# A change to a kernel

A Trainium2 kernel in Tile for eight cores. Each change is traced through the code before it is run; then its result is given, and at the end why.

## The inputs

From the reference program:

~~~python
D_MODEL = 1024
BATCH = 1
SEQ = 512
DEPTH = 2
N_MIXERS = 2
DN_HEADS = 8
DN_HEAD_DIM = 128
DN_INNER = DN_HEADS * DN_HEAD_DIM
DN_CONV = 4
DN_CHUNK = 64
DN_IN_COLS = 4 * DN_INNER + 2 * DN_HEADS
CV_WIDTH = 31
MEM_LEN = 256
XA_HEADS = 4
XA_HEAD_DIM = D_MODEL // XA_HEADS
D_FF = 4 * D_MODEL
N_DN_LAYERS = (DEPTH + 1) // 2
N_CV_LAYERS = DEPTH // 2
RMS_EPS = 1e-6
LN_EPS = 1e-5
kernel_name = "hybrid_deltanet_conformer_xattn_trunk"
~~~

The reference program's inputs, by name, type and shape, before any split over the cores:

~~~text
x: bfloat16 [1, 512, 1024]
mem: bfloat16 [1, 256, 1024]
dn_norm: bfloat16 [1, 1024]
dn_w_in: bfloat16 [1, 1024, 4112]
dn_w_conv: bfloat16 [1, 4, 3072]
dn_a_log: bfloat16 [1, 8]
dn_dt_bias: bfloat16 [1, 8]
dn_out_norm: bfloat16 [1, 128]
dn_w_out: bfloat16 [1, 1024, 1024]
cv_norm: bfloat16 [1, 1024]
cv_w_pw1: bfloat16 [1, 1024, 2048]
cv_b_pw1: bfloat16 [1, 2048]
cv_w_dw: bfloat16 [1, 31, 1024]
cv_b_dw: bfloat16 [1, 1024]
cv_ln_g: bfloat16 [1, 1024]
cv_ln_b: bfloat16 [1, 1024]
cv_w_pw2: bfloat16 [1, 1024, 1024]
cv_b_pw2: bfloat16 [1, 1024]
xa_norm: bfloat16 [2, 1024]
xa_mem_norm: bfloat16 [2, 1024]
xa_w_q: bfloat16 [2, 1024, 1024]
xa_w_kv: bfloat16 [2, 1024, 2048]
xa_w_o: bfloat16 [2, 1024, 1024]
mlp_norm: bfloat16 [2, 1024]
mlp_w_up: bfloat16 [2, 1024, 4096]
mlp_w_down: bfloat16 [2, 4096, 1024]
final_norm: bfloat16 [1024]
~~~

## The kernel

This version passes the check below.

~~~python
from concourse import bass, mybir
F16 = mybir.dt.float16
BF = mybir.dt.bfloat16
F32 = mybir.dt.float32
F32R = mybir.dt.float32r
AF = mybir.ActivationFunctionType
OP = mybir.AluOpType
AX = mybir.AxisListType
GROUPS = [list(range(8))]
C8 = ("core_a", "core_b", "hbm")
P = 128
def input_shard_spec():
    return {
        "dn_a_log": (None, C8),
        "dn_dt_bias": (None, C8),
        "dn_w_out": (None, None, C8),
        "cv_norm": (None, C8),
        "cv_w_dw": (None, None, C8),
        "cv_b_dw": (None, C8),
        "cv_ln_g": (None, C8),
        "cv_ln_b": (None, C8),
        "cv_w_pw2": (None, None, C8),
        "cv_b_pw2": (None, C8),
        "xa_w_o": (None, None, C8),
        "mlp_norm": (None, C8),
        "mlp_w_up": (None, None, C8),
        "mlp_w_down": (None, None, C8),
        "final_norm": (C8,),
    }
def kernel(tc, ins, outs):
    nc = tc.nc
    out = outs[0]
    V, G, T = nc.vector, nc.gpsimd, nc.tensor
    class Act:
        def __init__(self):
            self.load, self.seen = None, []
        def _dep(self, a, b):
            tc.add_manual_dep(a.ins, b.ins.name, mybir.DependencyInfo(mybir.DependencyClass.NoSync, mybir.DependencyReason.DATA), reason="table order")
        def preload(self, name):
            i = nc.scalar.preload_act_table_set(name)
            for s in self.seen:
                self._dep(i, s)
            self.load, self.seen = i, []
        def activation(self, *a, **k):
            i = nc.scalar.activation(*a, **k)
            if a[2] in (AF.Ln, AF.Exp, AF.Silu, AF.Tanh):
                self._dep(i, self.load)
                self.seen.append(i)
            return i
        def copy(self, *a, **k):
            return nc.scalar.copy(*a, **k)
    A = Act()
    A.preload("natural_log_exp_and_others")
    pid = nc.partition_id()
    head = pid // 2
    MM = 0.131
    XCH = 3.0
    import contextlib
    es = contextlib.ExitStack()
    with es:
        W = es.enter_context(tc.sbuf_pool(name="W", bufs=1))
        R = es.enter_context(tc.sbuf_pool(name="R", bufs=2))
        R1 = es.enter_context(tc.sbuf_pool(name="R1", bufs=1))
        X = es.enter_context(tc.sbuf_pool(name="X", bufs=1))
        TF = es.enter_context(tc.sbuf_pool(name="TF", bufs=12))
        TH = es.enter_context(tc.sbuf_pool(name="TH", bufs=4))
        PP = es.enter_context(tc.psum_pool(name="PP", bufs=8))
        EN = mybir.EngineType
        es.enter_context(tc.manual_schedule(engines={EN.SP}))
        KB = 1024
        def ps(shape=(P, 512), dt=F32):
            return PP.tile(list(shape), dt, name="ps")
        def tf():
            return TF.tile([P, 256], F32, name="tf")
        def th(dt):
            return TH.tile([P, 256], dt, name="th")
        def hxt(h):
            return R.tile([P, 2080], F16, name=f"hx{h}")
        def rx8(t):
            return t[:, 0:2048].rearrange("p (r f) -> p r f", r=8)
        def bc(ap, n):
            return ap.unsqueeze(1).broadcast_to([ap.shape[0], n, ap.shape[1]])
        def kp(ap):
            return ap.rearrange("(k p) f -> p k f", p=P)
        def w(shape, dt, name):
            return W.tile(shape, dt, name=name)
        d = w
        def sl(t):
            return slice(t * P, (t + 1) * P)
        HS = [slice(0, 256), slice(256, 512)]
        dma = nc.sync.dma_start
        xr = X.tile([P, 4, 1024], BF, name="xr", offset=0)
        xh = X.tile([P, 8, 512], F16, name="xh", offset=8 * KB)
        win = X.tile([P, 4, 8, P], BF, name="win", offset=16 * KB)
        memr = X.tile([P, 2, 1024], BF, name="memr", offset=24 * KB)
        rows = w([P, P], BF, "rows")
        rows2 = w([P, P], BF, "rows2")
        V.memset(rows[:], 0.0)
        V.memset(rows2[:], 0.0)
        rp = {}
        cnt = [0, 0]
        def row(which, name, ap, n):
            c = cnt[which]
            rp[name] = (which, c)
            dma(out=(rows, rows2)[which][c:c + n, :], in_=ap)
            cnt[which] += n
        def r128(ap):
            return ap.rearrange("l (k p) -> (l k) p", p=P)
        wba = w([P, 8, 2], BF, "wba")
        sc2 = w([P, 2], BF, "sc2")
        w_in = ins["dn_w_in"][0]
        def load_x(t):
            dma(out=xr[:, t, :], in_=ins["x"][0, t * P:(t + 1) * P, :])
        def load_in(j):
            dma(out=win[:, j], in_=kp(w_in[:, bass.ds(pid * P + 1024 * j, P)]))
        load_x(0)
        row(0, "dng", r128(ins["dn_norm"][:, :]), 8)
        load_x(1)
        for j in (1, 0):
            row(0, f"conv{j}", ins["dn_w_conv"][0, :, bass.ds(pid * P + 1024 * j, P)], 4)
        load_in(1)
        row(0, "conv2", ins["dn_w_conv"][0, :, bass.ds(pid * P + 2048, P)], 4)
        for j in range(2):
            dma(out=wba[:, :, j:j + 1], in_=kp(w_in[:, bass.ds(pid + 4096 + 8 * j, 1)]))
        load_x(2)
        dma(out=sc2[:, 0:1], in_=ins["dn_dt_bias"][0:1, 0:1].broadcast_to([P, 1]))
        load_x(3)
        dma(out=sc2[:, 1:2], in_=ins["dn_a_log"][0:1, 0:1].broadcast_to([P, 1]))
        load_in(2)
        row(1, "dno", ins["dn_out_norm"][:, :], 1)
        row(1, "xag", r128(ins["xa_norm"][:, :]), 16)
        row(1, "memg", r128(ins["xa_mem_norm"][:, :]), 16)
        load_in(0)
        row(1, "mlpg", ins["mlp_norm"][:, :], 2)
        row(1, "cvg", ins["cv_norm"][:, :], 1)
        row(1, "b1a", ins["cv_b_pw1"][0:1, bass.ds(pid * P, P)], 1)
        load_in(3)
        row(1, "b1g", ins["cv_b_pw1"][0:1, bass.ds(pid * P + 1024, P)], 1)
        row(1, "dw", ins["cv_w_dw"][0], 31)
        row(1, "bdw", ins["cv_b_dw"][:, :], 1)
        dma(out=memr[:], in_=ins["mem"][0].rearrange("(t p) f -> p t f", p=P))
        row(1, "lng", ins["cv_ln_g"][:, :], 1)
        row(1, "lnb", ins["cv_ln_b"][:, :], 1)
        row(1, "b2", ins["cv_b_pw2"][:, :], 1)
        wkv, wq, wo, wup, wdn = {}, {}, {}, {}, {}
        def load_xa(l):
            wkv[l] = w([P, 2, 8, 256], BF, "wkv")
            for j in range(2):
                dma(out=wkv[l][:, j], in_=kp(ins["xa_w_kv"][l][:, bass.ds(head * 256 + 1024 * j, 256)]))
                if j == 0:
                    wq[l] = w([P, 8, 256], BF, "wq")
                    dma(out=wq[l][:], in_=kp(ins["xa_w_q"][l][:, bass.ds(head * 256, 256)]))
        def load_o(l, **at):
            wo[l] = (X if at else W).tile([P, 8, P], BF, name=f"wo{l}", **at)
            dma(out=wo[l][:], in_=kp(ins["xa_w_o"][l]))
        def load_mlp(l, *at):
            wup[l] = X.tile([P, 8, 512], BF, name=f"wup{l}", offset=at[0]) if at else w([P, 8, 512], BF, f"wup{l}")
            dma(out=wup[l][:], in_=kp(ins["mlp_w_up"][l]))
            wdn[l] = X.tile([P, 8, 512], BF, name=f"wdn{l}", offset=at[1]) if at else w([P, 8, 512], BF, f"wdn{l}")
            dma(out=wdn[l][:], in_=ins["mlp_w_down"][l].rearrange("(r p m) f -> p r (m f)", p=P, m=4))
        load_xa(0)
        xc = w([P, 4, P], BF, "xc")
        dma(out=xc[:], in_=ins["x"][0, :, bass.ds(pid * P, P)].rearrange("(t p) f -> p t f", p=P))
        wout = w([P, 8, P], BF, "wout")
        dma(out=wout[:], in_=kp(ins["dn_w_out"][0]))
        load_o(0)
        load_mlp(0)
        fnb = w([P, P], BF, "fnb")
        dma(out=fnb[:], in_=ins["final_norm"][:].unsqueeze(0).broadcast_to([P, P]))
        def blockdiag(tile, b):
            G.memset(tile[:], 1.0)
            n = P // b
            t3 = tile[:].rearrange("p (n b) -> p n b", b=b)
            G.affine_select(out=t3, in_=t3, pattern=[[-b, n], [0, b]], compare_op=OP.is_ge, fill=0.0, base=0, channel_multiplier=1)
            G.affine_select(out=t3, in_=t3, pattern=[[b, n], [0, b]], compare_op=OP.is_ge, fill=0.0, base=b - 1, channel_multiplier=-1)
        idb = w([P, P], BF, "idb")
        G.memset(idb[:], 1.0)
        G.affine_select(out=idb[:], in_=idb[:], pattern=[[-1, P]], compare_op=OP.is_equal, fill=0.0, base=0, channel_multiplier=1)
        id16 = w([P, P], F16, "id16")
        V.tensor_copy(out=id16[:], in_=idb[:])
        idf = w([P, P], F32, "idf")
        V.tensor_copy(out=idf[:], in_=idb[:])
        onesb = w([P, P], BF, "onesb")
        V.memset(onesb[:], 1.0)
        onesf = w([P, P], F32, "onesf")
        V.memset(onesf[:], 1.0)
        onesk = w([8, P], F32R, "onesk")
        V.tensor_scalar(out=onesk[:], in0=onesf[0:8, :], scalar1=1.0 / 1024, scalar2=None, op0=OP.mult)
        onesr = w([8, P], F32R, "onesr")
        V.tensor_copy(out=onesr[:], in_=onesf[0:8, :])
        cst = w([P, 4], F32, "cst")
        V.memset(cst[:, 0:1], 1e-6)
        V.memset(cst[:, 1:2], 1e-5)
        V.memset(cst[:, 2:3], -2.772588722239781)
        V.memset(cst[:, 3:4], -0.5 * 4.852030263919617)
        e6, e5, ln16, qsc = (cst[:, i:i + 1] for i in range(4))
        triu = d([P, P], F32, "triu")
        G.memset(triu[:], 1.0)
        G.affine_select(out=triu[:], in_=triu[:], pattern=[[1, P]], compare_op=OP.is_ge, fill=0.0, base=0, channel_multiplier=-1)
        madd = d([P, P], F32, "madd")
        G.memset(madd[:], 0.0)
        G.affine_select(out=madd[:], in_=madd[:], pattern=[[1, P]], compare_op=OP.is_ge, fill=-1e30, base=0, channel_multiplier=-1)
        lvl = {}
        prev = id16
        for b in (2, 4, 8, 16, 32, 64, 128):
            bd = d([P, P], F16, f"bd{b}")
            if b < 128:
                blockdiag(bd, b)
            else:
                G.memset(bd[:], 1.0)
            m = d([P, P], F16, f"lv{b}")
            G.tensor_tensor(out=m[:], in0=bd[:], in1=prev[:], op=OP.subtract)
            lvl[b // 2] = m
            prev = bd
        upad = w([P, 32 + 512], F16, "upad")
        V.memset(upad[:, 0:32], 0.0)
        pre = [d([P, 516], F16, f"pre{j}") for j in range(3)]
        for j in range(3):
            V.memset(pre[j][:, 0:4], 0.0)
        vpar = nc.vector.partition_id() % 2
        ppar = nc.tensor.partition_id() % 2
        prms = []
        def params(rw_):
            pt = ps((P, P), BF)
            T.transpose(pt[:, :], rw_[:, :], idb[:])
            prm = w([P, P], F32, f"prm{len(prms)}")
            V.tensor_copy(out=prm[:], in_=pt[:])
            prms.append(prm)
        def col(name, i=0, n=1):
            which, c = rp[name]
            return prms[which][:, c + i:c + i + n]
        scf = w([P, 2], F32, "scf")
        nal = d([P, 1], F32, "nal")
        hres = w([P, 512], F32, "hres")
        cdiag = d([P, 12, P], BF, "cdiag")
        ddiag = w([P, 31, P], BF, "ddiag")
        dn = [{}, {}]
        at = [28 * KB]
        def y(shape, dt, name):
            n = shape[1] * (4 if dt == F32 else 2)
            t = X.tile(shape, dt, name=name, offset=at[0])
            at[0] += n
            return t
        def t2(h, dt, name):
            dn[h][name] = y([P, 256], dt, f"{name}{h}")
            return dn[h][name]
        def v2(ap):
            return ap[:].rearrange("p (t f) -> p t f", f=P)
        def xpart(h):
            ssx = d([P, 2], F32, f"ssx{h}")
            for i in range(2):
                t = 2 * h + i
                pk = ps((P, 1024), BF)
                for k in range(8):
                    T.transpose(pk[:, sl(k)], xr[:, t, sl(k)], idb[:])
                if t == 0:
                    params(rows)
                jk = R1.tile([P, 4, 256], F16, name="jk")
                if t != 1:
                    A.activation(jk[:], xr[:, t, :].rearrange("p (a b) -> p a b", a=4), AF.Square, accum_out=ssx[:, i:i + 1])
                else:
                    V.scalar_tensor_tensor(out=jk[:], in0=xr[:, t, :].rearrange("p (a b) -> p a b", a=4), scalar=1.0, in1=xr[:, t, :].rearrange("p (a b) -> p a b", a=4), op0=OP.mult, op1=OP.mult, accum_out=ssx[:, i:i + 1])
                V.tensor_tensor(out=xh[:, 0:5, sl(t)], in0=pk[:, 0:640].rearrange("p (k f) -> p k f", f=P), in1=col("dng", 0, 5).unsqueeze(2).broadcast_to([P, 5, P]), op=OP.mult)
                for k in range(5, 8):
                    A.activation(xh[:, k, sl(t)], pk[:, sl(k)], AF.Copy, scale=col("dng", k))
                yield 0.7, 0.8
            psx = ps((P, 256))
            for i in range(2):
                T.matmul(psx[:, sl(i)], lhsT=ssx[:, i:i + 1].broadcast_to([P, P]), rhs=idf[:], start=True, stop=True)
            rx = t2(h, F32, "rx")
            A.activation(rx[:], psx[:], AF.Ln, bias=e6, scale=1.0 / 1024)
            A.activation(rx[:], rx[:], AF.Exp, scale=-0.5)
            rxc = d([P, 2], F32, f"rxc{h}")
            A.activation(rxc[:], ssx[:], AF.Ln, bias=e6, scale=1.0 / 1024)
            A.activation(rxc[:], rxc[:], AF.Exp, scale=-0.5)
            dn[h]["rxc"] = rxc
            yield 0.5, 0.5, f"x{h}"
        def proj_in(h, j):
            pj = ps((P, 256))
            for k in range(8):
                T.matmul(pj[:], lhsT=win[:, j, k, :], rhs=xh[:, k, HS[h]], start=(k == 0), stop=(k == 7))
            return pj
        def conv_silu(h, j, nm, dt):
            pj = proj_in(h, j)
            if h == 0:
                for i in range(4):
                    V.tensor_scalar(out=cdiag[:, 4 * j + i, :], in0=idb[:], scalar1=col(f"conv{j}", i), scalar2=None, op0=OP.mult)
            V.tensor_tensor(out=pre[j][:, 4 + 256 * h:260 + 256 * h], in0=pj[:], in1=dn[h]["rx"][:], op=OP.mult)
            yield 8 * MM, 0.7
            pc = ps((P, 256))
            for i in range(4):
                T.matmul(pc[:], lhsT=cdiag[:, 4 * j + i, :], rhs=pre[j][:, 1 + i + 256 * h:257 + i + 256 * h], start=(i == 0), stop=(i == 3))
            yield 4 * MM, 0.2
            sg = tf()
            V.tensor_scalar(out=sg[:], in0=pc[:], scalar1=-40.0, scalar2=None, op0=OP.max)
            sigm(sg)
            o = dn[h][nm] = tf() if dt == F32 else t2(h, dt, nm)
            V.tensor_tensor(out=o[:], in0=pc[:], in1=sg[:], op=OP.mult)
            yield 0, 2.2
        def sigm(sg):
            A.activation(sg[:], sg[:], AF.Exp, scale=-1.0)
            A.activation(sg[:], sg[:], AF.Ln, bias=1.0)
            A.activation(sg[:], sg[:], AF.Exp, scale=-1.0)
        def l2(h, nm, bias, E):
            src = dn[h][nm]
            sq = th(BF)
            A.activation(sq[:], src[:], AF.Square)
            yield 0, 0.4
            p = ps((P, 256))
            T.matmul(p[:], lhsT=onesb[:], rhs=sq[:], start=True, stop=True)
            r = tf()
            A.activation(r[:], p[:], AF.Ln, bias=e6)
            if bias is None:
                A.activation(r[:], r[:], AF.Exp, scale=-0.5)
            else:
                A.activation(r[:], r[:], AF.Exp, scale=-0.5, bias=bias)
            n = t2(h, F16, nm + "n")
            E.tensor_tensor(out=n[:], in0=src[:], in1=r[:], op=OP.mult)
            yield MM, 1.3
        def gates(h):
            D_ = dn[h]
            yield f"x{h}"
            if h == 0:
                V.tensor_copy(out=scf[:], in_=sc2[:])
                A.activation(nal[:], scf[:, 1:2], AF.Exp)
            pab = ps((P, 2, 2))
            for i in range(2):
                for k in range(8):
                    T.matmul(pab[:, i, :], lhsT=xh[:, k, sl(2 * h + i)], rhs=wba[:, k, :], start=(k == 0), stop=(k == 7))
            ab = d([P, 2, 2], F32, f"ab{h}")
            V.tensor_tensor(out=ab[:], in0=pab[:], in1=D_["rxc"][:].unsqueeze(2).broadcast_to([P, 2, 2]), op=OP.mult)
            sp, sp2, g_, ncol = (d([P, 2], F32, f"{n}{h}") for n in ("sp", "sp2", "g_", "ncol"))
            beta = d([P, 2], F32, f"beta{h}")
            A.activation(sp[:], ab[:, :, 1], AF.Abs, bias=scf[:, 0:1])
            V.tensor_scalar(out=beta[:], in0=ab[:, :, 0], scalar1=-80.0, scalar2=None, op0=OP.max)
            A.activation(sp[:], sp[:], AF.Exp, scale=-1.0)
            A.activation(sp[:], sp[:], AF.Ln, bias=1.0)
            A.activation(beta[:], beta[:], AF.Exp, scale=-1.0)
            V.tensor_scalar(out=sp2[:], in0=ab[:, :, 1], scalar1=scf[:, 0:1], scalar2=0.0, op0=OP.add, op1=OP.max)
            V.tensor_tensor(out=sp[:], in0=sp[:], in1=sp2[:], op=OP.add)
            V.tensor_scalar(out=g_[:], in0=sp[:], scalar1=nal[:], scalar2=-1.0, op0=OP.mult, op1=OP.mult)
            V.tensor_scalar(out=beta[:], in0=beta[:], scalar1=1.0, scalar2=None, op0=OP.add)
            V.reciprocal(out=beta[:], in_=beta[:])
            yield 0.8, 2.0
            pgb = ps((P, 256))
            for i in range(2):
                T.matmul(pgb[:, sl(i)], lhsT=g_[:, i:i + 1].broadcast_to([P, P]), rhs=triu[:], start=True, stop=True)
            pgc = ps((P, 2))
            T.matmul(pgc[:], lhsT=triu[:], rhs=g_[:], start=True, stop=True)
            pbb = ps((P, 256))
            for i in range(2):
                T.matmul(pbb[:, sl(i)], lhsT=beta[:, i:i + 1].broadcast_to([P, P]), rhs=idf[:], start=True, stop=True)
            V.tensor_scalar(out=ncol[:], in0=pgc[:], scalar1=-1.0, scalar2=None, op0=OP.mult)
            E_ = tf()
            V.tensor_tensor(out=v2(E_), in0=v2(pgb), in1=bc(madd[:], 2), op=OP.add)
            dT = t2(h, F16, "dT")
            for i in range(2):
                A.activation(dT[:, sl(i)], E_[:, sl(i)], AF.Exp, bias=ncol[:, i:i + 1])
            dTb = t2(h, F16, "dTb")
            V.scalar_tensor_tensor(out=dTb[:], in0=pbb[:], scalar=-1.0, in1=dT[:], op0=OP.mult, op1=OP.mult)
            egc = t2(h, F32, "egc")
            A.activation(egc[:], pgb[:], AF.Exp)
            eg = d([P, 6], F32, f"eg{h}")
            A.activation(eg[:, 0:2], ncol[:], AF.Exp, scale=-1.0)
            V.tensor_tensor(out=eg[:, 2:4], in0=v2(pgb)[:, :, 127], in1=ncol[:], op=OP.add)
            A.activation(eg[:, 2:4], eg[:, 2:4], AF.Exp)
            V.scalar_tensor_tensor(out=eg[:, 4:6], in0=eg[:, 0:2], scalar=-1.0, in1=beta[:], op0=OP.mult, op1=OP.mult)
            D_["eg"], D_["beta"] = eg, beta
            yield 1.4, 1.2, f"g{h}"
        def qside(h):
            yield f"x{h}"
            yield from conv_silu(h, 0, "q", F32)
            yield from l2(h, "q", qsc, G)
            yield f"kn{h}"
            qd = t2(h, F16, "qd")
            G.tensor_tensor(out=qd[:], in0=dn[h]["qn"][:], in1=dn[h]["egc"][:], op=OP.mult)
            pai = ps((P, 256))
            for i in range(2):
                T.matmul(pai[:, sl(i)], lhsT=dn[h]["kn"][:, sl(i)], rhs=dn[h]["qn"][:, sl(i)], start=True, stop=True)
            ai = t2(h, F16, "ai")
            V.tensor_tensor(out=ai[:], in0=pai[:], in1=dn[h]["dT"][:], op=OP.mult)
            yield 0.2, 0.6, f"q{h}"
        def kside(h):
            yield f"kn{h}"
            yield f"g{h}"
            eg = dn[h]["eg"]
            pkt = ps((P, 256), F16)
            for i in range(2):
                T.transpose(pkt[:, sl(i)], dn[h]["kn"][:, sl(i)], id16[:])
            kgT, kdT = t2(h, F16, "kgT"), t2(h, F16, "kdT")
            for i in range(2):
                A.activation(kgT[:, sl(i)], pkt[:, sl(i)], AF.Copy, scale=eg[:, 4 + i:5 + i])
                V.tensor_scalar(out=kdT[:, sl(i)], in0=pkt[:, sl(i)], scalar1=eg[:, 2 + i:3 + i], scalar2=None, op0=OP.mult)
            yield 0.2, 0.8, f"kg{h}"
        def vside(h):
            yield f"x{h}"
            yield from conv_silu(h, 2, "v", F16)
            yield f"g{h}"
            pvt = ps((P, 256), F16)
            for i in range(2):
                T.transpose(pvt[:, sl(i)], dn[h]["v"][:, sl(i)], id16[:])
            vbT = t2(h, F16, "vbT")
            for i in range(2):
                V.tensor_scalar(out=vbT[:, sl(i)], in0=pvt[:, sl(i)], scalar1=dn[h]["beta"][:, i:i + 1], scalar2=None, op0=OP.mult)
            yield 0.2, 0.8, f"v{h}"
        def zside(h):
            yield f"x{h}"
            pz = proj_in(h, 3)
            zr = tf()
            V.tensor_tensor(out=zr[:], in0=pz[:], in1=dn[h]["rx"][:], op=OP.mult)
            sg = tf()
            V.tensor_scalar(out=sg[:], in0=zr[:], scalar1=-40.0, scalar2=None, op0=OP.max)
            sigm(sg)
            zs = t2(h, F32, "zs")
            G.tensor_tensor(out=zs[:], in0=zr[:], in1=sg[:], op=OP.mult)
            yield 8 * MM, 2.5, f"z{h}"
        state = {}
        def delta(h):
            D_ = dn[h]
            yield from xpart(h)
            yield from conv_silu(h, 1, "k", F32)
            yield from l2(h, "k", None, V)
            yield 0, 0, f"kn{h}"
            yield f"g{h}"
            kn = D_["kn"]
            pU = ps((P, 256))
            for i in range(2):
                T.matmul(pU[:, sl(i)], lhsT=kn[:, sl(i)], rhs=kn[:, sl(i)], start=True, stop=True)
            U = t2(h, F16, "U")
            V.tensor_tensor(out=U[:], in0=pU[:], in1=D_["dTb"][:], op=OP.mult)
            Fs = {}
            for b in (1, 2, 4, 8, 16, 32, 64):
                f = t2(h, F16, f"F{b}_")
                (V if b in (1, 2) else G).tensor_tensor(out=v2(f), in0=v2(U), in1=bc(lvl[b][:], 2), op=OP.mult)
                Fs[b] = f
            def pairs(nm):
                return [[y([P, P], F16, f"{nm}{j}_{2 * h + i}") for i in range(2)] for j in range(2)]
            def evac(i, out, p):
                if i == 0:
                    V.tensor_copy(out=out[:], in_=p[:])
                else:
                    A.copy(out[:], p[:])
            Z, TT, Vt = pairs("Z"), pairs("T"), pairs("V")
            for i in range(2):
                V.tensor_tensor(out=Z[0][i][:], in0=id16[:], in1=Fs[1][:, sl(i)], op=OP.add)
            yield 0.2, 1.3
            for i in range(2):
                p = ps((P, P), F16)
                T.transpose(p[:], Z[0][i][:], id16[:])
                evac(i, TT[0][i], p)
            yield 0.15, 0.5
            cur = 0
            for b in (2, 4, 8, 16, 32, 64):
                nx = 1 - cur
                for i in range(2):
                    p = ps((P, P))
                    T.matmul(p[:], lhsT=id16[:], rhs=id16[:], start=True, stop=False)
                    T.matmul(p[:], lhsT=Fs[b][:, sl(i)], rhs=TT[cur][i][:], start=False, stop=True)
                    evac(i, Vt[cur][i], p)
                yield 0.28, 0.5
                for i in range(2):
                    p = ps((P, P))
                    T.matmul(p[:], lhsT=Vt[cur][i][:], rhs=Z[cur][i][:], start=True, stop=True)
                    if b < 64:
                        p2 = ps((P, P))
                        T.matmul(p2[:], lhsT=Z[cur][i][:], rhs=Vt[cur][i][:], start=True, stop=True)
                        evac(i, TT[nx][i], p2)
                    evac(i, Z[nx][i], p)
                yield 0.28, 0.65
                cur = nx
            Zf = Z[cur]
            yield f"kg{h}"
            yield f"v{h}"
            wT = [y([P, P], F16, f"wT{h}{i}") for i in range(2)]
            for i in range(2):
                p = ps((P, P))
                T.matmul(p[:], lhsT=D_["kgT"][:, sl(i)], rhs=Zf[i][:], start=True, stop=True)
                A.copy(wT[i][:], p[:])
            po = ps((P, 256))
            for i in range(2):
                t = 2 * h + i
                pv = ps((P, P))
                T.matmul(pv[:], lhsT=Zf[i][:], rhs=D_["vbT"][:, sl(i)], start=True, stop=(t == 0))
                if i == 0 and t > 0:
                    yield 0.3, 0
                    yield "S1"
                if t > 0:
                    S16, Sf = state["S"]
                    T.matmul(pv[:], lhsT=wT[i][:], rhs=S16[:], start=False, stop=True)
                vn = y([P, P], F16, f"vn{t}")
                V.tensor_copy(out=vn[:], in_=pv[:])
                if i == 0:
                    yield f"q{h}"
                if t > 0:
                    T.matmul(po[:, sl(i)], lhsT=S16[:], rhs=D_["qd"][:, sl(i)], start=True, stop=False)
                yield 0.2, 0.45
                if t < 3:
                    pS = ps((P, P))
                    T.matmul(pS[:], lhsT=D_["kdT"][:, sl(i)], rhs=vn[:], start=True, stop=True)
                    S16n = y([P, P], F16, f"S16_{t}")
                    Sn = y([P, P], F32, f"S_{t}")
                    if t == 0:
                        V.tensor_copy(out=S16n[:], in_=pS[:])
                        A.copy(Sn[:], pS[:])
                    else:
                        gl = D_["egc"][:, i * P + 127:i * P + 128]
                        V.scalar_tensor_tensor(out=S16n[:], in0=Sf[:], scalar=gl, in1=pS[:], op0=OP.mult, op1=OP.add)
                        V.scalar_tensor_tensor(out=Sn[:], in0=Sf[:], scalar=gl, in1=pS[:], op0=OP.mult, op1=OP.add)
                    state["S"] = (S16n, Sn)
                T.matmul(po[:, sl(i)], lhsT=vn[:], rhs=D_["ai"][:, sl(i)], start=(t == 0), stop=True)
                yield 0.2, 0.45, f"S{t}"
            osq = th(BF)
            A.activation(osq[:], po[:], AF.Square)
            yield f"z{h}"
            oz = tf()
            V.scalar_tensor_tensor(out=oz[:], in0=po[:], scalar=col("dno"), in1=D_["zs"][:], op0=OP.mult, op1=OP.mult)
            yield 0, 0.5
            pq = ps((P, 256))
            T.matmul(pq[:], lhsT=onesb[:], rhs=osq[:], start=True, stop=True)
            ro = tf()
            A.activation(ro[:], pq[:], AF.Ln, bias=e6, scale=1.0 / 128)
            A.activation(ro[:], ro[:], AF.Exp, scale=-0.5)
            og = R.tile([P, 256], F16, name=f"pay{h}")
            V.tensor_tensor(out=og[:], in0=oz[:], in1=ro[:], op=OP.mult)
            D_["og"] = og
            yield 0, 0, f"dn{h}"
        KA, VM = {}, {}
        mm = {}
        def memprep():
            ssm = d([P, 2], F32, "ssm")
            for t in range(2):
                jk = R1.tile([P, 4, 256], F16, name="jk")
                V.scalar_tensor_tensor(out=jk[:], in0=memr[:, t, :].rearrange("p (a b) -> p a b", a=4), scalar=1.0, in1=memr[:, t, :].rearrange("p (a b) -> p a b", a=4), op0=OP.mult, op1=OP.mult, accum_out=ssm[:, t:t + 1])
                yield 0, 1.2
            rmc = w([P, 2], F32, "rmc")
            A.activation(rmc[:], ssm[:], AF.Ln, bias=e6, scale=1.0 / 1024)
            A.activation(rmc[:], rmc[:], AF.Exp, scale=-0.5)
            yield 0, 0.6
            pm = ps((P, 256))
            for t in range(2):
                T.matmul(pm[:, sl(t)], lhsT=rmc[:, t:t + 1].broadcast_to([P, P]), rhs=idf[:], start=True, stop=True)
            rmb = w([P, 256], F32, "rmb")
            V.tensor_copy(out=rmb[:], in_=pm[:])
            memT = w([P, 8, 256], BF, "memT")
            mm.update(rmc=rmc, rmb=rmb, memT=memT)
            yield 0.5, 0
            for k in range(0, 8, 2):
                pk = ps((P, 2, 256), BF)
                for kk in range(2):
                    for t in range(2):
                        T.transpose(pk[:, kk, sl(t)], memr[:, t, (k + kk) * P:(k + kk + 1) * P], idb[:])
                A.copy(memT[:, k:k + 2, :], pk[:])
                yield 0.3, 0.3
        def memside(l):
            if l == 0:
                yield from memprep()
            mn = w([P, 8, 256], F16, "mn")
            for k in range(8):
                V.tensor_scalar(out=mn[:, k, :], in0=mm["memT"][:, k, :], scalar1=col("memg", 8 * l + k), scalar2=None, op0=OP.mult)
            wqT = X.tile([P, 2, 1024], BF, name=f"wqT{l}", offset=24 * KB)
            for j in range(2):
                p = ps((P, 1024), BF)
                for k in range(8):
                    T.transpose(p[:, sl(k)], wq[l][:, k, sl(j)], idb[:])
                for i in range(2):
                    (V.tensor_copy if i else A.copy)(wqT[:, j, i * 512:(i + 1) * 512], p[:, i * 512:(i + 1) * 512])
                yield 0.6, 0.3
            KT = w([P, 2, 256], F16, "KT")
            for j in range(2):
                p = ps((P, 256))
                for k in range(8):
                    T.matmul(p[:], lhsT=wkv[l][:, 0, k, sl(j)], rhs=mn[:, k, :], start=(k == 0), stop=(k == 7))
                V.tensor_tensor(out=KT[:, j, :], in0=p[:], in1=mm["rmb"][:], op=OP.mult)
                yield 8 * MM, 0.3
            Vm = w([P, 2, 256], F16, f"Vm{l}")
            Am = w([P, 8, 256], F16, f"Am{l}")
            KA[l], VM[l] = Am, Vm
            for m in range(2):
                p = ps((P, 256))
                for k in range(8):
                    T.matmul(p[:], lhsT=mn[:, k, sl(m)], rhs=wkv[l][:, 1, k, :], start=(k == 0), stop=(k == 7))
                A.activation(Vm[:, m, :], p[:], AF.Copy, scale=mm["rmc"][:, m:m + 1])
                yield 8 * MM, 0.3
            for k in range(8):
                p = ps((P, 256))
                for j in range(2):
                    T.matmul(p[:], lhsT=wqT[:, j, sl(k)], rhs=KT[:, j, :], start=(j == 0), stop=(j == 1))
                if k % 2:
                    V.tensor_scalar(out=Am[:, k, :], in0=p[:], scalar1=col("xag", 8 * l + k), scalar2=None, op0=OP.mult)
                else:
                    A.activation(Am[:, k, :], p[:], AF.Copy, scale=col("xag", 8 * l + k))
                yield 2 * MM, 0.3
            yield 0, 0.3, f"mem{l}"
        def prep():
            yield 0, 9.0
            params(rows2)
            hr = ps((P, 512), BF)
            for t in range(4):
                T.transpose(hr[:, sl(t)], xc[:, t, :], idb[:])
            V.tensor_copy(out=hres[:], in_=hr[:])
            yield 0.3, 0.5, "hres"
        def memory():
            yield 0, 35.0
            yield "hres"
            yield from memside(0)
            for j in range(31):
                if j % 3 == 2:
                    A.activation(ddiag[:, j, :], idb[:], AF.Copy, scale=col("dw", j))
                else:
                    V.tensor_scalar(out=ddiag[:, j, :], in0=idb[:], scalar1=col("dw", j), scalar2=None, op0=OP.mult)
                yield 0, 0.3
            yield 0, 0, "ddiag"
            yield "xa1"
            yield from memside(1)
        late = {}
        def loads():
            yield "x0"
            yield "x1"
            for n in ("k", "q", "v", "z", "g"):
                for h in range(2):
                    yield f"{n}{h}" if n != "k" else f"kn{h}"
            load_mlp(1, 0, 8 * KB)
            late["pw1"] = pw1 = X.tile([P, 2, 8, P], BF, name="pw1", offset=16 * KB)
            for j in range(2):
                dma(out=pw1[:, j], in_=kp(ins["cv_w_pw1"][0][:, bass.ds(pid * P + 1024 * j, P)]))
            late["pw2"] = pw2 = X.tile([P, 8, P], BF, name="pw2", offset=20 * KB)
            dma(out=pw2[:], in_=kp(ins["cv_w_pw2"][0]))
            load_o(1, offset=22 * KB)
            yield 0, 0, "loads"
            yield "mem0"
            load_xa(1)
            yield 0, 6.0, "xa1"
        def exchange(h, parts):
            with tc.collective(replica_groups=GROUPS, shared_outs=[p[0] for p in parts], sems=len(parts), stream=f"s{h}") as cc:
                incs = []
                for i, (dst, src, kind, pat) in enumerate(parts):
                    incs.append(cc.remote_dma_broadcast_einops(dst, src, remote_sem=cc.sems[i], **{kind: pat}))
                for i, (dst, src, kind, pat) in enumerate(parts):
                    cc.wait_inc(cc.sems[i], incs[i], acquire=[dst])
        AGP = "R p f -> S p R f"
        A2AP = "R p S f -> S p R f"
        ROWP = "R p f -> S (R p) f"
        def gather(h, src):
            dst = rx8(hxt(h))
            exchange(h, [(dst, src, "repeat", AGP)])
            return dst
        def half(h):
            hv = hres[:, HS[h]]
            def proj(src, wt, pair=False):
                p = ps((P, 256))
                for k in range(8):
                    if pair:
                        rhs = src.rearrange("p r (j t) -> p r j t", j=2)[:, 2 * (k // 2):2 * (k // 2) + 2, k % 2, :]
                    else:
                        rhs = src[:, k, :]
                    T.matmul(p[:], lhsT=wt[:, k, :], rhs=rhs, start=(k == 0), stop=(k == 7))
                return p
            def send(p, base, gain=None, scaled=None):
                pay = R.tile([P, 256], F16, name=f"pay{h}")
                if gain is None:
                    V.tensor_tensor(out=pay[:], in0=p[:], in1=base, op=OP.add)
                else:
                    V.scalar_tensor_tensor(out=pay[:], in0=p[:], scalar=gain, in1=scaled, op0=OP.mult, op1=OP.add)
                V.tensor_tensor(out=hv, in0=p[:], in1=base, op=OP.add)
                sq = th(BF)
                A.activation(sq[:], hv, AF.Square)
                yield 0, 1.1
                pr = ps((1, 256))
                T.matmul(pr[:], lhsT=onesb[:, 0:1], rhs=sq[:], start=True, stop=True)
                rw = R1.tile([1, 512], F32R, name=f"rw{h}")
                A.copy(rw[:, 0:256], pr[:])
                hx = rx8(hxt(h))
                rr = R1.tile([8, 512], F32R, name=f"rr{h}")
                exchange(h, [(hx, pay[:], "repeat", AGP), (rr[:, 0:256], rw[:, 0:256], "repeat", ROWP)])
                st["hx"], st["rr"] = hx, rr
                yield MM, 2.3
            def rbc(rr):
                p = ps((P, 256))
                T.matmul(p[:], lhsT=onesr[:], rhs=rr[:, 0:256], start=True, stop=True)
                r = tf()
                A.activation(r[:], p[:], AF.Ln, bias=e6, scale=1.0 / 1024)
                A.activation(r[:], r[:], AF.Exp, scale=-0.5)
                return r
            def scaled_res(gain):
                t = R1.tile([P, 256], F32, name=f"hg{h}")
                V.tensor_scalar(out=t[:], in0=hv, scalar1=gain, scalar2=None, op0=OP.mult)
                return t
            def xattn(l):
                hx, rr = st["hx"], st["rr"]
                p = ps((P, 256))
                for k in range(8):
                    T.matmul(p[:], lhsT=hx[:, k, bass.ds(ppar * P, P)], rhs=KA[l][:, k, :], start=(k == 0), stop=(k == 7))
                    if k == 4:
                        rsel = R1.tile([8, P], F32, name=f"rsel{h}")
                        V.tensor_copy(out=rsel[:], in_=rr[:, bass.ds(vpar * P, P)])
                        p2 = ps((P, 1))
                        T.matmul(p2[:], lhsT=rsel[:], rhs=onesf[0:8, 0:1], start=True, stop=True)
                rs = R1.tile([P, 4], F32, name=f"rs{h}")
                A.activation(rs[:, 0:1], p2[:], AF.Ln, bias=e6, scale=1.0 / 1024)
                A.activation(rs[:, 0:1], rs[:, 0:1], AF.Exp, scale=-0.5, bias=ln16)
                V.reduce_max(out=rs[:, 1:2], in_=p[:], axis=AX.X)
                V.tensor_scalar(out=rs[:, 2:3], in0=rs[:, 1:2], scalar1=rs[:, 0:1], scalar2=-1.0, op0=OP.mult, op1=OP.mult)
                pe = R1.tile([P, 256], F16, name=f"pe{h}")
                A.activation(pe[:], p[:], AF.Exp, scale=rs[:, 0:1], bias=rs[:, 2:3], accum_out=rs[:, 3:4])
                iv = R1.tile([P, 1], F32, name=f"iv{h}")
                V.reciprocal(out=iv[:], in_=rs[:, 3:4])
                dg = R1.tile([P, P], F16, name=f"dg{h}")
                V.tensor_scalar(out=dg[:], in0=id16[:], scalar1=iv[:], scalar2=None, op0=OP.mult)
                yield 8 * MM + 0.1, 2.2
                ptr = ps((P, 256))
                for m in range(2):
                    T.matmul(ptr[:, sl(m)], lhsT=pe[:, sl(m)], rhs=dg[:], start=True, stop=True)
                pT_ = R1.tile([P, 256], F16, name=f"pT{h}")
                V.tensor_copy(out=pT_[:], in_=ptr[:])
                hg = scaled_res(col("mlpg", l))
                yield MM, 0.7
                po_ = ps((P, 256))
                for j in range(2):
                    for m in range(2):
                        T.matmul(po_[:, sl(j)], lhsT=VM[l][:, m, sl(j)], rhs=pT_[:, sl(m)], start=(m == 0), stop=(m == 1))
                po16 = R.tile([P, 256], F16, name=f"pay{h}")
                A.copy(po16[:], po_[:])
                ao = gather(h, po16[:])
                yield 2 * MM, XCH
                p = proj(ao, wo[l], pair=True)
                yield 8 * MM, 0.2
                yield from send(p, hv, col("mlpg", l), hg[:])
            def up(l):
                hx, rr = st["hx"], st["rr"]
                rb, parts = None, []
                wv = wup[l][:].rearrange("p k (q m) -> p k m q", m=4)
                for m in range(4):
                    p = ps((P, 256))
                    for k in range(8):
                        T.matmul(p[:], lhsT=wv[:, k, m, :], rhs=hx[:, k, :], start=(k == 0), stop=(k == 7))
                        if rb is None and k == 3:
                            rb = rbc(rr)
                    ur = tf()
                    V.scalar_tensor_tensor(out=ur[:], in0=p[:], scalar=0.0, in1=rb[:], op0=OP.max, op1=OP.mult)
                    mid = R1.tile([P, 256], F16, name=f"mid{m}{h}")
                    A.activation(mid[:], ur[:], AF.Square)
                    hm = X.tile([P, 8, 256], F16, name=f"hm{m}{h}", offset=(28 + 16 * h + 4 * m) * KB)
                    parts.append((hm[:], mid[:], "repeat", AGP))
                    if m < 3:
                        yield 8 * MM + 0.1, 0
                exchange(h, parts)
                return [p_[0] for p_ in parts]
            def mlp(l, gain):
                hm = yield from up(l)
                hg = scaled_res(gain)
                yield 8 * MM, 1.0
                p = ps((P, 256))
                for m in range(4):
                    for r in range(8):
                        T.matmul(p[:], lhsT=wdn[l][:, r, sl(m)], rhs=hm[m][:, r, :], start=(m + r == 0), stop=(m == 3 and r == 7))
                    yield 8 * MM, 0.4
                yield from send(p, hv, gain, hg[:])
            def conv():
                pw1, pw2 = late["pw1"], late["pw2"]
                hx, rr = st["hx"], st["rr"]
                pgt = ps((P, 256))
                for k in range(8):
                    T.matmul(pgt[:], lhsT=pw1[:, 1, k, :], rhs=hx[:, k, :], start=(k == 0), stop=(k == 7))
                    if k == 3:
                        rb = rbc(rr)
                sg = tf()
                V.tensor_tensor(out=sg[:], in0=pgt[:], in1=rb[:], op=OP.mult)
                V.tensor_scalar(out=sg[:], in0=sg[:], scalar1=col("b1g"), scalar2=-40.0, op0=OP.add, op1=OP.max)
                sigm(sg)
                pa = ps((P, 256))
                for k in range(8):
                    T.matmul(pa[:], lhsT=pw1[:, 0, k, :], rhs=hx[:, k, :], start=(k == 0), stop=(k == 7))
                ta = tf()
                V.tensor_tensor(out=ta[:], in0=pa[:], in1=rb[:], op=OP.mult)
                V.scalar_tensor_tensor(out=upad[:, 32 + 256 * h:288 + 256 * h], in0=ta[:], scalar=col("b1a"), in1=sg[:], op0=OP.add, op1=OP.mult)
                hb = R1.tile([P, 256], F32, name=f"hg{h}")
                V.tensor_scalar(out=hb[:], in0=hv, scalar1=col("b2"), scalar2=None, op0=OP.add)
                yield 16 * MM + 0.5, 2.2
                pc = ps((P, 256))
                for j in range(31):
                    T.matmul(pc[:], lhsT=ddiag[:, j, :], rhs=upad[:, 2 + j + 256 * h:258 + j + 256 * h], start=(j == 0), stop=(j == 30))
                c16 = th(F16)
                V.tensor_scalar(out=c16[:], in0=pc[:], scalar1=col("bdw"), scalar2=None, op0=OP.add)
                csq = th(BF)
                A.activation(csq[:], pc[:], AF.Square, bias=col("bdw"))
                yield 31 * MM, 0.7
                pst = ps((1, 512))
                T.matmul(pst[:, 0:256], lhsT=onesb[:, 0:1], rhs=c16[:], start=True, stop=True)
                T.matmul(pst[:, 256:512], lhsT=onesb[:, 0:1], rhs=csq[:], start=True, stop=True)
                rw = R1.tile([1, 512], F32R, name=f"rw{h}")
                A.copy(rw[:], pst[:])
                rr2 = R1.tile([8, 512], F32R, name=f"rr{h}")
                exchange(h, [(rr2[:], rw[:], "repeat", ROWP)])
                yield 2 * MM, 2.2
                p = ps()
                T.matmul(p[:], lhsT=onesk[0:8, :], rhs=rr2[:], start=True, stop=True)
                va = tf()
                A.activation(va[:], p[:, 0:256], AF.Square)
                mu = tf()
                V.tensor_scalar(out=mu[:], in0=p[:, 0:256], scalar1=col("bdw"), scalar2=None, op0=OP.subtract)
                V.tensor_tensor(out=va[:], in0=p[:, 256:512], in1=va[:], op=OP.subtract)
                V.tensor_scalar(out=va[:], in0=va[:], scalar1=0.0, scalar2=None, op0=OP.max)
                A.activation(va[:], va[:], AF.Ln, bias=e5)
                A.activation(va[:], va[:], AF.Exp, scale=-0.5)
                xc_ = tf()
                V.tensor_tensor(out=xc_[:], in0=pc[:], in1=mu[:], op=OP.subtract)
                V.tensor_tensor(out=xc_[:], in0=xc_[:], in1=va[:], op=OP.mult)
                V.tensor_scalar(out=xc_[:], in0=xc_[:], scalar1=col("lng"), scalar2=col("lnb"), op0=OP.mult, op1=OP.add)
                sg = tf()
                V.tensor_scalar(out=sg[:], in0=xc_[:], scalar1=-40.0, scalar2=None, op0=OP.max)
                sigm(sg)
                y = R.tile([P, 256], F16, name=f"pay{h}")
                V.tensor_tensor(out=y[:], in0=xc_[:], in1=sg[:], op=OP.mult)
                yy = gather(h, y[:])
                yield 8 * MM, 4.0 + XCH
                p = proj(yy, pw2)
                yield 8 * MM, 0.2
                yield from send(p, hb[:])
            def last_mlp(l):
                hm = yield from up(l)
                p = ps((P, 2, P))
                for t in range(2):
                    T.matmul(p[:, t, :], lhsT=hv[:, sl(t)], rhs=idf[:], start=(t == 0), stop=False)
                yield 8 * MM, 1.0
                for m in range(4):
                    for r in range(8):
                        for t in range(2):
                            T.matmul(p[:, t, :], lhsT=hm[m][:, r, sl(t)], rhs=wdn[l][:, r, sl(m)], start=False, stop=(t == 1 and m == 3 and r == 7))
                    if m < 3:
                        yield 8 * MM, 0.4
                yf = R1.tile([P, 2, 65], F32, name=f"yf{h}")
                V.tensor_tensor(out=yf[:].bitcast(F16)[:, :, 0:P], in0=p[:], in1=bc(fnb[:], 2), op=OP.mult)
                jk = tf()[:].rearrange("p (t f) -> p t f", t=2)
                for t in range(2):
                    A.activation(jk[:, t, :], p[:, t, :], AF.Square, accum_out=yf[:, t, 64:65])
                fx = R.tile([P, 1040], F32, name=f"hx{h}")
                dst = fx[:].rearrange("p (r t f) -> p r t f", r=8, t=2)
                d16 = fx[:].bitcast(F16).rearrange("p (r t f) -> p r t f", r=8, t=2)
                exchange(h, [(dst.rearrange("p r t f -> p r (t f)"), yf[:].rearrange("p t f -> p (t f)"), "repeat", AGP)])
                yield 8 * MM, 4.0
                rf = R1.tile([P, 2], F32, name=f"rf{h}")
                V.tensor_reduce(out=rf[:], in_=dst[:, :, :, 64].rearrange("p r t -> p t r"), op=OP.add, axis=AX.X)
                A.activation(rf[:], rf[:], AF.Ln, bias=e6, scale=1.0 / 1024)
                A.activation(rf[:], rf[:], AF.Exp, scale=-0.5)
                yo = X.tile([P, 2, 8, P], BF, name=f"yo{h}", offset=(16 + 4 * h) * KB)
                V.tensor_scalar(out=yo[:, 0], in0=d16[:, :, 0, 0:P], scalar1=rf[:, 0:1], scalar2=None, op0=OP.mult)
                A.activation(yo[:, 1, 4:8], d16[:, 4:8, 1, 0:P], AF.Copy, scale=rf[:, 1:2])
                V.tensor_scalar(out=yo[:, 1, 0:4], in0=d16[:, 0:4, 1, 0:P], scalar1=rf[:, 1:2], scalar2=None, op0=OP.mult)
                for t in range(2):
                    r0 = h * 256 + t * P
                    (nc.sync, nc.scalar)[t].dma_start(out=out[0, r0:r0 + P, :], in_=yo[:, t].rearrange("p r f -> p (r f)"))
            st = {}
            yield from delta(h)
            ao = gather(h, dn[h]["og"][:])
            yield 0, 1.5 + XCH
            yield "hres"
            p = proj(ao, wout)
            yield 8 * MM, 0.2
            yield from send(p, hv)
            yield "mem0"
            yield from xattn(0)
            yield "dn1"
            yield from mlp(0, col("cvg"))
            yield "loads"
            yield "ddiag"
            yield from conv()
            yield "mem1"
            yield from xattn(1)
            yield from last_mlp(1)
        def merge(gens):
            ready, t = {i: 0.0 for i in range(len(gens))}, 0.0
            done, held = {}, {}
            while ready:
                t = max(t, min(ready.values()))
                i = min(i for i in ready if ready[i] <= t)
                try:
                    r = next(gens[i])
                except StopIteration:
                    del ready[i]
                    continue
                if isinstance(r, str):
                    if r in done:
                        ready[i] = max(t, done[r])
                    else:
                        held.setdefault(r, []).append(i)
                        del ready[i]
                    continue
                t += r[0]
                ready[i] = t + r[1]
                if len(r) > 2:
                    done[r[2]] = t + r[1]
                    for j in held.pop(r[2], []):
                        ready[j] = done[r[2]]
        h0, h1 = half(0), half(1)
        merge([h0, gates(0), kside(0), vside(0), qside(0), h1, gates(1), kside(1), vside(1), qside(1), zside(0), zside(1), loads(), prep(), memory()])
~~~

## The check

Each version is built for the chip and then run in the instruction-level simulator with its race detector on. The run must end, and the outputs must be finite and agree with the reference within bounds. A version can fail by a data race, a semaphore race, a deadlock, NaN or inf, wrong values, a read of memory that it has not written, or a refusal by the build. The simulator fills memory that was never written with NaN and refuses most reads of bytes that still belong to an earlier tile. Tile gives a tile its slot at its first write; tiles of one tag take their slots in the order in which the code first writes them, while other ready work may be reordered; a deadlock over slots is found when the kernel is built. The race detector takes semaphore waits and drains, with what follows from them, as order. Queue order serves between TensorE's matmuls and transposes, except in the row-tile case below; on another engine it does not order a compute instruction's write after an earlier compute instruction's read, whatever the distance. It also counts as data races, when nothing orders them, two engines on one PSUM bank and 32-partition quadrant, reads included; two matmuls from different row tiles of one tiling mode into one bank and quadrant; and two Pool instructions in which different Q7 cores both read or both write the same 16 partitions, the cores being counted from each operand's start partition. A wait on an engine's compute instruction covers its earlier compute instructions. Most reads of SBUF or PSUM bytes last written under another tensor's name are refused, padding included.

## Change 1, to the kernel above

~~~diff
--- before.py
+++ after.py
@@ -872,7 +872,7 @@
             done, held = {}, {}
             while ready:
                 t = max(t, min(ready.values()))
-                i = min(i for i in ready if ready[i] <= t)
+                i = min((i for i in ready if ready[i] <= t), key=lambda i: (i != 5 or "dn1" not in done, i))
                 try:
                     r = next(gens[i])
                 except StopIteration:
~~~

### Trace

1. The diff has one hunk. In `merge`, the choice among ready generators becomes `min(..., key=lambda i: (i != 5 or "dn1" not in done, i))`. It allocates no buffer, bank, semaphore or tag; only the emission order of the Python generators changes.

2. Which generator is 5? The list is `[h0, gates(0), kside(0), vside(0), qside(0), h1, ...]`, so 5 is `h1`. Before `dn1` is in `done`, every key is `(True, i)`, the old order. Afterwards `h1` has `(False, 5)` and beats `h0` whenever both are ready.

3. Can emission order alter meaning? Tile takes dependences from the order in which the code writes accesses, so a read emitted before its producer gets no RAW edge. Values passed from h0 to h1 without a string token are therefore the places to test.

4. `state["S"]`: `h1` waits on `yield "S1"`, and all of `delta(1)` precedes `dn1`. This closes. The `hx`, `rr`, `pay` and `hm` tiles carry `h` in their names. The `hm` region overlays delta tiles, but both halves pass `yield "dn1"` first. These close.

5. `upad` is shared. Half 0 writes columns 32:288 and half 1 writes 288:544; the memset covers only 0:32. The conv reads `upad[:, 2 + j + 256 * h:258 + j + 256 * h]`. For h=1, j=0 this is 258:514, j=15 is 273:529, j=30 is 288:544. Trips j=0..29 thus need columns 258:288, written only by h0's `scalar_tensor_tensor`. No token orders this; only h0 running ahead did.

6. Does h1 catch h0? `memory` starts at 35 and needs about 18 units of its own, so `mem0` comes at 53 or later. An unloaded delta chain is near 27, contention raising it to roughly 35–40 for `dn1`; gather, `wout` and `send` add about 9. Both halves should then be held at `mem0` and released together at a time called 0. This estimate is the softest part.

7. From there, h1 goes first. First xattn step: h1 0→1.15 (ready 3.35), h0 1.15→2.3 (ready 4.5). The last `send` step: h1 ends 10.87, ready 13.17; h0 ends 11.07, ready 13.37.

8. In `up`, the first three yields are `8 * MM + 0.1, 0`, so h1 stays ready and runs all four steps, 13.17→17.67, while h0 is starved. The halves then alternate: h1's `wdn` steps end at 19.87, 22.07, 24.27, 26.37; h0's `up` ends at 25.32. h1's `send` steps fall at 27.42 and 28.87, making it ready near 31.3. h0's last `wdn` step ends at 31.77.

9. Could `ddiag` hold both and realign them? Its 31 zero-time steps plus marker fill gaps: about 30 before 13.17, and the rest near 27.4, 29.0 and 30.4. It is done by about 30; `loads` is earlier. If it were slightly late, h0 would still have both `send` steps left, so they would not be realigned.

10. The conv: h1's first segment runs 31.77→34.37 and yields `16 * MM + 0.5, 2.2`, so it is ready near 36.57. h0's `send` steps come at 34.37 and 35.47, making it ready near 37.9. h1's second segment, the 31 matmuls, is emitted near 36.6, before h0's conv segment. A step of `memside(1)` can shift this by about 1.05, to at most 37.62, still before 37.9.

11. The first such matmul has columns 258:288 in its moving operand with no earlier write under `upad`. `upad` is a bufs=1 tile in W, and nothing else writes those columns. The memory is unwritten and carries the simulator's NaN fill. h0's later write would be ordered after the read as WAR, which does not help.

12. Other places: `yo1` at offset 20 KB overlays `pw2` and `wo1`; h1 finishing first could emit its write of `yo1` while h0 still needs them, and that write would have to wait for their last use, but that is after the conv. PSUM slots: each segment opens few `ps` tiles and `pc` is one held bank per half, so eight slots give no evident cycle. Streams `s0` and `s1` are separate and every core emits the same order.

13. The forecast is that h1's depthwise conv is emitted ahead of h0's write to `upad`, giving a read of unwritten columns. It may show as NaN instead. The remaining doubt is the hand-run virtual clock: were h0 about 1.5 units earlier, the producer would come first.

Verdict before the run: it reads memory that it has not written, or goes out of bounds (chance of passing: 17 in 100).

### Result

The version read memory that it had not written, or went out of bounds.

~~~text
concourse.bass_interp.WorkerFailure: Worker process crashed during simulation: 1 (exit code 1), 2 (exit code 1), 3 (exit code 1), 4 (exit code 1), 5 (exit code 1), 6 (exit code 1), 7 (exit code 1), 8 (exit code 1)
Worker 1 raised RuntimeError: Attempt to read data for sbuf tensor upad_249 (id: 46) accessed memory that's partially uninitialized
(The other workers' errors are in this exception's `raised`, and on stderr.)
~~~

## Trying a fix

Steps 5 and 11 found it: the partly uninitialized `upad_249` is `upad`, whose columns 258:288 half 1 reads for j=0..29 of its 31 matmuls before half 0 has written 32:288. The changed key in `merge` set it off. The repair tried here supplies a token that half 1 waits on, set by half 0 after its `upad` write.

~~~diff
--- before.py
+++ after.py
@@ -776,5 +776,7 @@
                 hb = R1.tile([P, 256], F32, name=f"hg{h}")
                 V.tensor_scalar(out=hb[:], in0=hv, scalar1=col("b2"), scalar2=None, op0=OP.add)
-                yield 16 * MM + 0.5, 2.2
+                yield 16 * MM + 0.5, 2.2, f"u{h}"
+                if h:
+                    yield "u0"
                 pc = ps((P, 256))
                 for j in range(31):
~~~

Half 1 cannot emit its depthwise matmuls until half 0 has emitted its `upad` write, so every column read has an earlier writer. Half 0 waits for no later token of half 1, so `merge` cannot stall. The priority stays. The risk left is the new order near `yo1` over `pw2` and `wo1`, or slots of `ps` and `tf`; the long exchange delays and `mem1` should keep half 0 close enough, with no added tile. Chance of passing: 85 in 100.

The patched version passed the check.

The pass confirms that the token `u0` puts half 0's `upad` write ahead of half 1's depthwise reads, and that neither the slots nor `yo1` fail in the new order; the patched version was not run on a chip. It does not confirm any virtual clock time. The patch cures the fault and keeps the changed key. It gives up half 1's freedom to emit its depthwise matmuls before half 0's first conv segment.

## Why change 1 failed

Tile derives dependences from the order in which accesses are written, so a read emitted before its producer has none. In the kernel above, `min(i for i in ready if ready[i] <= t)` gives ties to `h0`, and that emission order alone protected the columns.

A chip would be harmed too (not run): the code's convolution would use stale bytes as the first half's last columns.

The trace in hindsight. The forecast of change 1 was right. Step 5 decided it, with the shared columns and no token between the halves; steps 7 to 10 put half 1 ahead. Recounted: `memory` takes about 17.9 units up to `mem0`, and 30 `ddiag` steps fit before 13.17. The last `ddiag` step and the marker come near 27.4 and 27.7, and `memside(1)` starts at once, since `xa1` is done. Steps 8 to 10 leave most of its steps out, so their later times are false: half 1's last `send` step before the conv ends near 29.5, not 28.87, and half 0's last `wdn` step near 35.8, not 31.77. Half 1's second conv segment then starts near 37.0 and half 0's write comes near 43.6, not 37.9. The order they give is right, and the margin is wider than the 1.5 units of step 13. Step 6 was an estimate, as it says. The result settles step 13's doubt about the order and about "may show as NaN instead": the read was refused. It does not confirm the individual clock times. Step 12's `yo1` overlay on `pw2` and `wo1` was not reached in the failing version; the patched version has the same offsets and passed.

To carry over. When a change alters the order in which interleaved generators emit code, list every tile that one generator reads and another writes, and check that a token, or another order that the change cannot alter, puts each write before the reads that need it.
